# A change to a kernel

A Trainium2 kernel in Tile. Each change is traced through the code before it is run; then its result is given, and at the end why.

## The inputs

From the reference program:

~~~python
D_MODEL = 1024
BATCH = 1
SEQ = 256
DEPTH = 2
PLE_DIM = 256
Q_BLOCK = 128
RNN_WIDTH = 512
RNN_BLOCKS = 8
CONV_WIDTH = 4
LRU_C = 8.0
DSA_HEADS = 8
DSA_HEAD_DIM = 64
IDX_HEADS = 4
IDX_DIM = 64
DSA_TOPK_MAX = 256
MLA_HEADS = 16
MLA_Q_LORA = 512
MLA_KV_LORA = 256
MLA_NOPE = 64
MLA_ROPE = 32
MLA_V = 64
ROPE_BASE = 10000.0
D_FF = 4 * D_MODEL
DN_ALPHA = (2 * DEPTH) ** 0.25
DN_BETA = (8 * DEPTH) ** -0.25
LN_EPS = 1e-5
RMS_EPS = 1e-6
N_EVEN = (DEPTH + 1) // 2
N_ODD = DEPTH // 2
EVEN_SPLITS = (RNN_WIDTH, RNN_WIDTH, DSA_HEADS * DSA_HEAD_DIM, DSA_HEAD_DIM, DSA_HEAD_DIM,
               IDX_HEADS * IDX_DIM, IDX_DIM, IDX_HEADS)
EVEN_IN = sum(EVEN_SPLITS)
EVEN_MIX = RNN_WIDTH + DSA_HEADS * DSA_HEAD_DIM
MLA_DOWN = MLA_Q_LORA + MLA_KV_LORA + MLA_ROPE
MLA_MIX = MLA_HEADS * MLA_V
MIX_WIDTH = D_MODEL // 2
RET_HEAD_DIM = 128
RET_HEADS = MIX_WIDTH // RET_HEAD_DIM
RET_CHUNK = 128
RWKV_HEAD_DIM = 64
RWKV_HEADS = MIX_WIDTH // RWKV_HEAD_DIM
AAA_LORA = 64
def setup_inputs(seed=0):
    out = dict(first_inputs(seed))
    for name, value in second_inputs(seed + 1).items():
        if name != "x":
            out[name + "_2"] = value
    return out
def setup_inputs(seed=0):
    import zlib
    import numpy as np
    out = dict(_drawn_inputs(seed))
    spreads = {}
    factors = {'hy_conv_b': 5.038,
     'hy_ga_b': 8.0,
     'hy_gx_b': 8.0,
     'mla_q_norm': 8.0,
     'mla_kv_norm': 8.0,
     'norm1_g_2': 3.151,
     'norm2_g_2': 3.28,
     'final_norm_g_2': 8.563,
     'b_gate_2': 8.0,
     'ret_gn_g_2': 8.0,
     'rwkv_k_k_2': 32.28,
     'rwkv_k_a_2': 4.115,
     'rwkv_gn_g_2': 31.327,
     'b_router_group_2': 7.672,
     'b_router_expert_2': 14.646}
    for name, (base, spread) in spreads.items():
        noise = np.random.default_rng([zlib.crc32(name.encode()), seed]).standard_normal(out[name].shape)
        drawn = base * np.exp(spread * noise) if base else spread * noise
        out[name] = __import__('jax').numpy.asarray(drawn.astype(out[name].dtype))
    for name, factor in factors.items():
        out[name] = (out[name] * factor).astype(out[name].dtype)
    return out
~~~

## The kernel

This version passes the check below. Parts that the changes do not touch are left out, as marked.

~~~python
# ... lines 1 to 3 stand in the diff
import concourse.bass as bass
import concourse.tile as tile
from concourse import mybir
FT = mybir.dt.float32
FR = mybir.dt.float32r
BF = mybir.dt.bfloat16
I32 = mybir.dt.int32
U32 = mybir.dt.uint32
AF = mybir.ActivationFunctionType
OP = mybir.AluOpType
AX = mybir.AxisListType
ENG = mybir.EngineType
PSUM = bass.MemoryType.PSUM
T = 256
D = 1024
L = 2
ALPHA = 4.0 ** 0.25
NEG = -1.0e30
VECS = [
    ("ln1_g", 16), ("ln1_b", 16), ("ln2_g", 16), ("ln2_b", 16),
    ("hy_conv_w", 16), ("hy_conv_b", 4), ("hy_ga_b", 4), ("hy_gx_b", 4), ("hy_lambda", 4),
    ("mla_q_norm", 4), ("mla_kv_norm", 2),
    ("c_2", 8), ("norm1_g_2", 16), ("norm2_g_2", 16), ("final_norm_g_2", 8),
    ("b_ada_2", 96), ("b_gate_2", 48), ("ret_gn_g_2", 8), ("rwkv_mu_2", 28),
    ("rwkv_w0_2", 8), ("rwkv_a0_2", 8), ("rwkv_k_k_2", 8), ("rwkv_k_a_2", 8),
    ("rwkv_r_k_2", 8), ("rwkv_gn_g_2", 8), ("conv_w_2", 24),
]
VOFF = {}
_o = 0
for _n, _k in VECS:
    VOFF[_n] = (_o, _k)
    _o += _k
# ... lines 36 to 44 left out
def constants():
# ... lines 46 to 76 left out
    return {"con": np.concatenate([c[n] for n, _ in CSIZE], axis=1), "rope": rope.astype(f), "dec": dec, "rel": rel}
# ... lines 78 to 91 left out
def layout(a):
    g = {}
    g["vec"] = np.concatenate(
        [np.asarray(a[n]).reshape(-1, 128) for n, _ in VECS], axis=0).T
    g.update(constants())
# ... lines 97 to 114 left out
    order = [4 * (2 * (rc // 2) + o // 2) + 2 * (rc % 2) + o % 2 for rc in range(4) for o in range(4)]
    r = w[:, order, 64:].reshape(512, 2, 256)
    rot = np.concatenate([w[:, order, 80:], w[:, order, 64:80]], axis=2).reshape(512, 2, 256)
# ... lines 118 to 138 left out
    for n in ("w_exp_gate", "w_exp_up"):
        g[n] = rowwise(a[n + "_2"], 4, 512)[:, :, :, 0]
    g["w_exp_down"] = rowwise(a["w_exp_down_2"], 4, 512)[:, :, 0]
# ... lines 142 to 149 left out
class Prog:
    def __init__(self, ctx, tc, g, out):
        self.tc, self.nc, self.g, self.out = tc, tc.nc, g, out
        nc = self.nc
        self.down = self.ple = self.r = None
        self.sums = None
        self.fine = False
        self.cst = ctx.enter_context(tc.tile_pool(name="cst", bufs=1))
        self.wp = ctx.enter_context(tc.tile_pool(name="wp", bufs=7))
        self.ps = ctx.enter_context(tc.tile_pool(name="ps", bufs=8, space=PSUM))
        self.sm = ctx.enter_context(tc.tile_pool(name="sm", bufs=4))
# ... lines 161 to 164 left out
        w, w1 = (self.wp.tile([128, 2048], FT, name="w", tag="w") for _ in range(2))
# ... lines 166 to 173 left out
    def consts(self):
# ... lines 175 to 181 left out
        for n, m in ((2, 1), (4, 1), (8, 128)):
            self.onesP[n] = self.cst.tile([128, m], FT, name=f"onesP{n}")
            nc.gpsimd.memset(self.onesP[n], 1.0 / (4096 * n))
        self.modc = self.cst.tile([128, L, 48], FT, name="modc")
        self.om = self.cst.tile([128, 28], FT, name="om")
        nc.vector.tensor_scalar(self.om, self.v("rwkv_mu_2", 0, 28), -1.0, 1.0, op0=OP.mult, op1=OP.add)
        self.eps = {}
        for e in (1e-5, 1e-6, 64e-5):
            self.eps[e] = self.cst.tile([128, 1], FT, name=f"eps{len(self.eps)}")
            nc.gpsimd.memset(self.eps[e], e)
        self.ones = self.cst.tile([128, 128], FT, name="ones")
        nc.gpsimd.memset(self.ones, 1.0)
        self.onerow = self.ones[:1]
        self.identb = self.cst.tile([128, 128], BF, name="identb")
        nc.vector.tensor_copy(self.identb, self.ident)
    def enter(self, phase):
        if self.phase == phase:
            return
        self.leave()
        self.phase, self.stack = phase, ExitStack()
        if phase == "dense":
            self.ap = self.rp = self.pool("ap_dense")
            self.sp = self.pool("sp_dense", 3)
            self.slots = {"t4": 16, "t2": 10, "t1": 8}
        elif phase == "mix":
            self.right = ExitStack()
            self.rp = self.pool("rp_mix", right=True)
            self.ap = self.pool("ap_mix")
            self.sp = self.pool("sp_mix", 2)
            self.slots = {"t4": 7, "h4": 4, "r4": 9, "t2": 8, "t1": 6}
        else:
            if not self.ring:
                self.open_ring()
            self.ap = self.rp = self.pool("ap_moe")
            self.ring2 = self.pool("ring2", 3)
            self.slots = {"t4": 4, "t2": 2, "t1": 4}
    def pool(self, name, bufs=1, right=False):
        p = self.tc.tile_pool(name=name, bufs=bufs, reuse_waits="tile", side="right" if right else "left")
        return (self.right if right else self.stack).enter_context(p)
    def open_ring(self):
        if self.right:
            self.right.close()
        self.right = ExitStack()
        self.ring = self.pool("ring", 7, True)
        self.turn = 0
    def leave(self):
        if self.phase:
            self.ada_end()
            self.stack.close()
            if self.phase == "moe":
                self.right.close()
                self.right = self.ring = None
        self.phase = None
    def c(self, n, a=0, b=None):
        o, k = COFF[n]
        return self.con[:, o + a:o + (k if b is None else b)]
    def v(self, n, a, k=1):
        o, _ = VOFF[n]
        return self.vec[:, o + a:o + a + k]
    def ordered(self):
        return self.tc.manual_schedule(engines={ENG.PE, ENG.Activation, ENG.DVE, ENG.Pool})
    def table(self, func, after=None):
        junk = self.sm.tile([128, 1], FT, name="junk", tag="junk", bufs=1)
        e = self.eps[1e-5]
        self.nc.scalar.activation(junk, e if after is None else after, func, bias=e, scale=0.0)
    def bank(self):
        return self.ps.tile([128, 512], FT, name="bank", tag="bank")
    def t4(self, name, dt=FT, tag="t4"):
        pool = self.rp if tag == "r4" else self.ap
        return pool.tile([128, 1024], dt, name=name, tag=tag, bufs=self.slots[tag])
    def t2(self, name, dt=FT):
        return self.rp.tile([128, 512 * 4 // mybir.dt.size(dt)], dt, name=name, tag="t2", bufs=self.slots["t2"])
    def t1(self, name, dt=FT):
        return self.ap.tile([128, 256 * 4 // mybir.dt.size(dt)], dt, name=name, tag="t1", bufs=self.slots["t1"])
    def q4(self, name, dt=FT, tag="t4"):
        return self.t4(name, dt, tag).rearrange("p (c t) -> p c t", c=4)
    def r4(self, name, dt=FT):
        return self.q4(name, dt, "r4")
    def act(self, name, n=8, dt=FT, tag="t4"):
        return Act([self.q4(f"{name}{k}", dt, tag) for k in range(n // 4)])
    @staticmethod
    def halves(t, kc):
        return [t[:, 1024 * h:1024 * h + 1024].rearrange("p (c n) -> p c n", c=kc) for h in range(2)]
    def wload(self, ap, kc, row=0, col=0, n=2):
        t = self.wp.tile([128, 2048], FT, name="w", tag="w")
        self.nc.sync.dma_start(t[:, :1024 * n], ap[row, col][:, :1024 * n])
        return self.halves(t, kc)
    def wsplit(self, src, kc, fresh=False, pool=False):
        nc = self.nc
        h = self.t4("fh", FR) if fresh else self.sp.tile([128, 1024], FR, name="wh", tag="wh")
        hv = h.rearrange("p (c n) -> p c n", c=kc)
        nc.scalar.activation(hv, src, AF.Copy)
        l = self.t4("fl", FR) if fresh else self.sp.tile([128, 1024], FR, name="wl", tag="wl")
        lv = l.rearrange("p (c n) -> p c n", c=kc)
        (nc.gpsimd if fresh or pool else nc.vector).tensor_tensor(lv, src, hv.bitcast(FT), op=OP.subtract)
        return hv, lv
    def split(self, src, h, l):
        self.nc.scalar.activation(h, src, AF.Copy)
        self.nc.vector.tensor_tensor(l, src, h.bitcast(FT), op=OP.subtract)
    def mm3(self, out, wh, wl, wc, xh, xl, kc, x0=0, start=True, stop=True, ks=None):
        te = self.nc.tensor
        for k in ks or range(kc):
            a, b = wh[:, k, wc:wc + 128], wl[:, k, wc:wc + 128]
            te.matmul(out, a, xh[x0 + k], start=start and k == 0, stop=False, skip_group_check=True)
            te.matmul(out, a, xl[x0 + k], start=False, stop=False, skip_group_check=True)
            te.matmul(out, b, xh[x0 + k], start=False, stop=stop and k == kc - 1, skip_group_check=True)
    def gemm(self, *a, **k):
        for _ in self.gemm_steps(*a, **k):
            pass
    def gemm_steps(self, ap, kc, c0, nblk, x, evac, fresh=False, pool=(), first=None):
        tb = 2048 // kc // 128
        xb = max(1, 1024 // kc // 128)
        for j in range(0, nblk, tb):
            nb = min(tb, nblk - j)
            v = first.pop(0) if first else self.wload(ap, kc, 0, c0 * kc // 2048 + j // tb, -(-nb // xb))
# ... lines 297 to 323 left out
    def weave(self, main, side, rate, endless=False):
        res, credit = [None, None], 0.0
        live = True
        while live:
            units = None
            try:
                units = next(main)
# ... lines 331 to 333 left out
            while side and (credit > 0 or not (live or endless)):
                try:
                    credit -= next(side)
# ... lines 337 to 339 left out
    def beside(self, main, side):
        res, need, live = [None, None], 0.0, [True, True]
        while live[0] or live[1]:
            if live[0] and (need <= 0 or not live[1]):
                try:
                    need += next(main)
# ... lines 346 to 349 left out
            elif live[1]:
                try:
                    n = next(side)
# ... lines 353 to 358 left out
    def partial(self, z, n, pre=None):
        nc = self.nc
        ps = self.bank()
# ... lines 362 to 367 left out
        s = self.t1("part")
        nc.vector.tensor_copy(s[:m], ps[:m, :T])
        return s[:m], m
    def rstd_tokens(self, sq, n, eps, fill=lambda n: None, units=0, out=None):
        s, m = self.partial(sq, n)
        fill(units)
        return self.rstd_end(s, m, n, eps, out)
    def rstd_sums(self, sums, n, eps, out=None):
        s = self.t1("part")
        self.nc.vector.tensor_copy(s, sums[:, :T])
        return self.rstd_end(s, 128, n, eps, out)
    def rstd_end(self, s, m, n, eps, out=None):
        nc = self.nc
        ps = self.bank()
        for i in range(2):
            nc.tensor.matmul(ps[:, i:i + 1], s[:, i * 128:(i + 1) * 128], self.onesP[n][:m, :1], start=True, stop=True)
        r = self.sm.tile([128, 2], FT, name="rstd", tag="rstd", bufs=2) if out is None else out
# ... lines 385 to 392 left out
    def rstd(self, sq, n, eps, fill=lambda n: None, units=(0, 0)):
        r = self.by_token(self.rstd_tokens(sq, n, eps, fill, units[0]))
        fill(units[1])
        return r
    def rms(self):
        r, self.r = self.r, None
        if r is None:
            r = self.rstd_tokens(self.squares(self.x), 8, 1e-6)
        return r
    def squares(self, z, tag="t4"):
        o = Act([self.q4("sq", tag=tag) for _ in z.q])
        for a, b in zip(o.q, z.q):
            for h in (0, 2):
                self.nc.scalar.activation(a[:, h:h + 2], b[:, h:h + 2], AF.Square)
        return o
    def bc(self, r):
        return r[:, None, :].to_broadcast([128, 4, T])
    def layer_norm(self, z, gname, bname, i, y, h=None, l=None, fill=lambda n: None, n=(0, 0, 0, 0), pre=None, post=None):
        nc = self.nc
        with self.ordered():
# ... lines 413 to 417 left out
            sq = Act([self.q4("sq") for _ in z.q])
# ... lines 419 to 436 left out
            if h is None:
                self.r = self.rstd_tokens(sq, 8, 1e-6, lambda n: (self.ada_take(), fill(n)), n[4])
# ... lines 439 to 441 left out
    def start(self):
        nc = self.nc
        self.xh, self.xl = self.act("xh", 8, FR), self.act("xl", 8, FR)
# ... lines 445 to 450 left out
    def softmax_pair(self, lg, n, scale, hs=2):
        nc = self.nc
        mx = self.sm.tile([128, 4], FT, name="mx", tag="mx", bufs=4)
        nc.vector.tensor_reduce(mx[:, :hs], lg, axis=AX.X, op=OP.max)
        nc.vector.tensor_scalar(mx[:, :hs], mx[:, :hs], -scale, None, op0=OP.mult)
        p = (self.t1 if hs * n <= T else self.t2)("pr")[:, :hs * n].rearrange("p (h n) -> p h n", h=hs)
        sm = self.sm.tile([128, 4], FT, name="smx", tag="smx", bufs=4)
# ... lines 458 to 464 left out
    def pv_pair(self, p0, p1, v, outh, outl):
# ... lines 466 to 473 left out
        ta = self.t2("pta").rearrange("p (u t) -> p u t", u=2)
        nc.vector.tensor_copy(ta, a)
        tb = self.t1("ptb").rearrange("p (u t) -> p u t", u=2)
# ... lines 477 to 487 left out
    def hy_index(self, iq, ikv, vt, mask):
        nc = self.nc
        ps = self.bank()
# ... lines 491 to 496 left out
        for i in range(2):
            n = 128 * (i + 1)
            isc = self.t1("isc")
            ps = [self.bank().rearrange("p (u t) -> p u t", u=2) for _ in range(2)]
# ... lines 501 to 506 left out
            for u in range(2):
                r = self.t2("rl").rearrange("p (u t) -> p u t", u=2)
                nc.scalar.activation(r[:, :, :n], ps[u][:, :, :n], AF.Relu)
                rl.append(r)
# ... lines 511 to 518 left out
            c3 = self.t1("c3")[:, :128]
# ... lines 520 to 522 left out
            for k in range(8):
                if k % 2 == 0:
                    yield
                m8 = self.sm.tile([128, 8], FT, name="m8", tag="m8", bufs=2)
# ... lines 527 to 530 left out
            mb = self.t1("mb", BF)
            nc.vector.tensor_copy(mb[:, :n], isc[:, :n])
            mask.append(mb)
    def hy_recurrent(self, xr, gy, mh, ml):
# ... lines 535 to 543 left out
        for wn, bn in (("hy_ga_w", "hy_ga_b"), ("hy_gx_w", "hy_gx_b")):
            w = self.t2(wn).rearrange("p (c d) -> p c d", c=4)
# ... lines 546 to 553 left out
            sg.append(o)
        ra, ix = sg
        sc = self.sm.tile([128, 8, 4], FT, name="lam", tag="lam", bufs=1)
# ... lines 557 to 586 left out
    def hy_attention(self, qq, kk, slp, rel, mask, vt, mh, ml):
        nc = self.nc
        def logits(hq):
            pr = {}
            for i in range(2):
                n = 128 * (i + 1)
                lg = [self.bank().rearrange("p (u t) -> p u t", u=2) for _ in range(2)]
# ... lines 594 to 622 left out
    def hybrid(self):
# ... lines 624 to 626 left out
        kk = self.t1("kk")
# ... lines 628 to 646 left out
        for _ in range(2):
            next(steps)
        self.consts()
        for _ in range(2):
            next(steps)
        vt = self.t1("vt")[:, :136].rearrange("p (i c) -> p i c", i=2)
# ... lines 653 to 655 left out
        rel = self.t1("rel", BF)[:, :T]
        relf = self.t1("relf")
        nc.scalar.dma_start(relf, g["rel"])
        nc.vector.tensor_copy(rel, relf)
        slp = self.t2("slp", BF).rearrange("p (h t) -> p h t", h=8)
        for h in range(8):
            nc.vector.tensor_scalar(slp[:, h], self.identb, 8.0 * 2.0 ** -(h + 1), None, op0=OP.mult)
        mh, ml = self.act("mh", 8, FR), self.act("ml", 8, FR)
# ... lines 664 to 669 left out
    def mla_start(self):
        dn = self.act("dn")
        self.down = dn, self.gemm_steps(self.g["mla_w_down"], 8, 0, 8, (self.xh, self.xl), self.to_act(dn), True)
        next(self.down[1])
    def mla(self):
        nc, g = self.nc, self.g
        rope = self.t2("rope").rearrange("p (c t) -> p c t", c=2)
        nc.scalar.dma_start(rope, g["rope"])
        cos, sin = rope[:, 0], rope[:, 1]
        if not self.down:
            self.mla_start()
            next(self.down[1])
        dn, down = self.down
        part = {}
        self.ada_end()
        for _ in range(3):
            next(down)
        self.weave(self.mla_norm(part, "mla_kv_norm", dn, 0, 2), down, 1.0)
        kr = self.t1("kr")
# ... lines 689 to 726 left out
        mh, ml = self.act("mh", 8, FR), self.act("ml", 8, FR)
        czb = self.t1("czb", BF)[:, :128]
        nc.vector.tensor_copy(czb, self.c("cz"))
        up = self.gemm_steps(g["mla_w_uq"], 4, 0, 16, part["mla_q_norm"], evac)
        for _ in range(8):
            next(up)
        def side():
            yield from up
            yield from self.ada_side()
        def logits(hq):
            pr = {}
            for i in range(2):
                n = 128 * (i + 1)
                qs = slice(i * 128, (i + 1) * 128)
                lg = [self.bank().rearrange("p (u t) -> p u t", u=2) for _ in range(2)]
# ... lines 742 to 761 left out
        def attention():
            last = None
            for hq in range(5):
                if hq == 2:
                    for _ in up:
# ... lines 767 to 780 left out
    def mla_norm(self, part, name, dn, c0, n):
# ... lines 782 to 788 left out
        h, l = self.q4("lh", FR), self.q4("ll", FR)
# ... lines 790 to 801 left out
    def mix_out(self, w, m):
        nc = self.nc
        def evac(j, n, ps):
            xs = self.x.two(j, n)
            nc.vector.scalar_tensor_tensor(xs, xs, ALPHA, ps[:, :n * T], op0=OP.mult, op1=OP.add)
        for k, _ in enumerate(self.gemm_steps(w, 8, 0, 8, m, evac)):
            if k == 1:
                self.ple_parts()
    def ple_load(self, i):
        pt = self.t2("pt").rearrange("p (c t) -> p c t", c=2)
        self.nc.scalar.dma_start(pt, self.g["pT"][i].rearrange("p (c t) -> p c t", c=2))
        self.ple = i, pt
    def ple_parts(self):
        i, pt = self.ple
        pth = self.t2("pth", FR).rearrange("p (c t) -> p c t", c=2)
        ptl = self.t2("ptl", FR).rearrange("p (c t) -> p c t", c=2)
# ... lines 818 to 820 left out
        for half in w:
            h, l = (self.t4("pw", FR).rearrange("p (c n) -> p c n", c=2) for _ in range(2))
            self.split(half, h, l)
            ws.append((h, l))
        self.ple = ws, (Act([pth]), Act([ptl]))
    def ple_units(self, sums):
        ws, x = self.ple
        self.ple = None
        for j in range(8):
            if j % 2 == 0:
                sums.append(self.bank())
            self.mm3(sums[-1][:, j % 2 * T:(j % 2 + 1) * T], *ws[j // 4], j % 4 * 128, *x, 2)
            yield
    def mlp(self, i):
        nc, g = self.nc, self.g
        h, hh, hl = self.act("h"), self.act("hh", 8, FR), self.act("hl", 8, FR)
# ... lines 837 to 841 left out
        def fill(n):
            for _ in range(n):
                next(units, None)
        def first(q):
            rh, rl = self.act("rh", 8, FR), self.act("rl", 8, FR)
            def evac(j, n, ps):
                r = self.t2("sg")
# ... lines 849 to 856 left out
        ahead = first(0)
        self.layer_norm(self.x, "ln1_g", "ln1_b", i, h, hh, hl, fill, (1, 5, 1, 1), lambda: next(ahead[2]))
        fill(8)
        e = self.act("e")
        for k, ps in enumerate(sums):
            nc.scalar.activation(e.two(2 * k), ps, AF.Copy)
        xs = self.x.two
        def evac_g(j, n, ps):
            s = self.t2("sg")
            nc.scalar.activation(s[:, :n * T], ps[:, :n * T], AF.Sigmoid)
            nc.vector.tensor_tensor(e.two(j, n), e.two(j, n), s[:, :n * T], op=OP.mult)
            nc.vector.scalar_tensor_tensor(xs(j, n), h.two(j, n), ALPHA, e.two(j, n), op0=OP.mult, op1=OP.add)
        acc = [self.bank() for _ in range(4)]
# ... lines 870 to 878 left out
        for q in range(4):
            rh, rl, steps = first(q) if q else ahead
            if done:
                for _ in range(2):
                    next(steps)
                second(*done)
            for _ in steps:
# ... lines 886 to 889 left out
        for j in range(4):
            nc.vector.tensor_tensor(xs(2 * j, 2), xs(2 * j, 2), acc[j], op=OP.add)
        if i == 0:
            self.xh, self.xl = self.act("xh", 8, FR), self.act("xl", 8, FR)
            self.layer_norm(self.x, "ln2_g", "ln2_b", i, self.x, self.xh, self.xl, self.ada_fill, (1, 5, 2, 3), self.mla_start,
                            lambda: next(self.down[1]))
# ... lines 896 to 909 left out
    def setup_second(self):
# ... lines 911 to 922 left out
        pi = self.t1("pi", I32)
        nc.sync.dma_start(pi, self.g["pos"].to_broadcast([128, T]))
        ang = self.t1("ang")
# ... lines 926 to 928 left out
        for j in (0, 1):
            k = self.t1("turns")
# ... lines 931 to 934 left out
            r = self.t1("angr")
# ... lines 936 to 962 left out
    def ada_fill(self, n):
        for _ in range(n):
            next(self.ada_gen, None)
    def ada_take(self):
        self.ada_end()
        if self.ada_sums:
            self.ada_fill(self.ada_done % 1 != 0)
            first, ps = self.ada_sums
            r = self.t1("adr")
# ... lines 972 to 974 left out
    def ada_end(self):
        if self.ada_last:
# ... lines 977 to 982 left out
            b, _ = VOFF["b_ada_2"]
            two = lambda a: a.rearrange("p (s u) -> p s u", u=2)
            self.nc.vector.tensor_tensor(two(self.modc.rearrange("p l j -> p (l j)")[:, o]),
# ... lines 986 to 992 left out
    def ada_side(self):
        while True:
            self.ada_fill(2)
            yield 0.5
    def mod_gain(self, l, which):
        m = self.modc[:, l, which * 24:which * 24 + 24]
        gn = self.sm.tile([128, 8], FT, name="gn", tag="gn", bufs=2)
# ... lines 1000 to 1002 left out
    def rms_split(self, l, r, h, lo):
        nc = self.nc
        gn, m = self.mod_gain(l, 0)
        for k in range(9):
            if k < 8:
                y = self.t1("rmy")
# ... lines 1009 to 1014 left out
    def head_rstd(self, sq, ones, nh, eps, units, scale=1.0, clamp=None):
        nc = self.nc
        ps = self.bank()
        for c in range(4):
            nc.tensor.matmul(ps[32 * c:32 * c + 32, :T], ones[:, 0:128:4], sq[:, c], start=True, stop=True)
        r = self.t1("hr")
# ... lines 1021 to 1027 left out
        out = [self.bank().rearrange("p (c t) -> p c t", c=2) for _ in range(2)]
# ... lines 1029 to 1035 left out
    def head_mean(self, y, ones):
        out = [self.bank().rearrange("p (c t) -> p c t", c=2) for _ in range(2)]
# ... lines 1038 to 1040 left out
    def head_norm(self, y, ones, nh, scale, eps, units, tag="t4"):
# ... lines 1042 to 1052 left out
    def rwkv(self, l, x):
# ... lines 1054 to 1057 left out
        dst[12], dst[13] = self.t1("wa"), self.t1("gd")
# ... lines 1059 to 1065 left out
        for k, _ in enumerate(self.gemm_steps(g["w_in"][l], 8, 2048, 14, x, evac, True)):
# ... lines 1067 to 1071 left out
        lora = self.t2("lora")
        sc.dma_start(lora, g["lora"][l])
        glora = self.t2("glora")
# ... lines 1075 to 1077 left out
        pb = [[self.bank() for _ in range(2)] for _ in range(2)]
# ... lines 1079 to 1123 left out
        be, et = av, pi
# ... lines 1125 to 1132 left out
        pend = self.sm.tile([128, 4, 4], FT, name="pend", tag="pend", bufs=1)
# ... lines 1134 to 1149 left out
    def rwkv_chunks(self, b, kr, be, et, vv, pend, Y):
# ... lines 1151 to 1157 left out
        bvk = v5(self.t4("bvk", tag="r4"))
        tok = []
        for src in (None, be, et, vv):
# ... lines 1161 to 1168 left out
            else:
                tok.append(v4(self.t2("tok")))
                sc.activation(tok[-1], ps, AF.Copy)
        tb, tE, tv = tok
        gab = []
        for src in (be, et):
            ps = [v4(self.bank()) for _ in range(2)]
# ... lines 1176 to 1183 left out
            o = v5(self.t4("gab", tag="r4"))
# ... lines 1185 to 1187 left out
            gab.append(o)
# ... lines 1189 to 1200 left out
        X, XT = P8(self.t2("X")), P8(self.t2("XT"))
# ... lines 1202 to 1206 left out
        for lev in range(1, 5):
            t = each(lambda n, p: (gaf[p, n, :64], X[p, n]))
            tm = P8(self.t2("tm"))
# ... lines 1210 to 1216 left out
        ps = P8(self.bank())
# ... lines 1218 to 1220 left out
        tm = P8(self.t2("tm"))
# ... lines 1222 to 1224 left out
        ps = P8(self.bank())
# ... lines 1226 to 1237 left out
        nw = v5(self.t4("nw", tag="r4"))
# ... lines 1239 to 1246 left out
        def bypar(skip, *fns):
            out = []
            for par in range(2):
# ... lines 1250 to 1258 left out
                out.append(ps)
# ... lines 1260 to 1266 left out
        N0 = cht(self.t2("N0"))
# ... lines 1268 to 1271 left out
        MT = cht(self.t2("MT"))
# ... lines 1273 to 1277 left out
        RT = cht(self.t2("RT"))
# ... lines 1279 to 1289 left out
        for c in range(1, 4):
# ... lines 1291 to 1298 left out
            if c < 3:
                Z2 = self.t1("Z")[:, :128].rearrange("p (h t) -> p h t", h=2)
# ... lines 1301 to 1305 left out
    def parts(self, y, tag="t4"):
        h, l = self.q4("yh", FR, tag), self.q4("yl", FR, tag)
        self.split(y, h, l)
        return Act([h]), Act([l])
    def retention(self, l, x):
# ... lines 1311 to 1317 left out
        def rotate(t, b):
            s = t[:, 2 * b:2 * b + 2]
            r = self.t2("rot").rearrange("p (c t) -> p c t", c=2)
# ... lines 1321 to 1325 left out
        vt = self.t4("rvt").rearrange("p (i c) -> p i c", i=2)
        ps = [self.bank() for _ in range(2)]
# ... lines 1328 to 1346 left out
    def retain(self, l, q, k, vt, sg):
# ... lines 1348 to 1353 left out
        def weights(h):
            s0 = self.bank()
            te.matmul(s0[:, :T], k[:, h, :128], q[:, h], start=True, stop=True)
            te.matmul(s0[:, T:T + 128], k[:, h, 128:], q[:, h, 128:], start=True, stop=True)
            p.append(self.t2("rp"))
            ve.tensor_tensor(p[h][:, :T], s0[:, :T], dec[:, h], op=OP.mult)
            ve.tensor_tensor(p[h][:, T:T + 128], s0[:, T:T + 128], dec[:, h, :128], op=OP.mult)
        weights(0)
        for h in range(4):
            if h < 3:
                weights(h + 1)
# ... lines 1365 to 1398 left out
    def router(self, l):
        nc = self.nc
        gn, m = self.mod_gain(l, 1)
        ps = self.bank()
# ... lines 1403 to 1405 left out
        cr = self.sm.tile([128, 40], FT, name="cr", tag="cr", bufs=1)
# ... lines 1407 to 1409 left out
    def route_sums(self, l, j):
# ... lines 1411 to 1414 left out
        sq = [self.t1("rsq") for _ in range(2)]
# ... lines 1416 to 1423 left out
    def route_logits(self):
# ... lines 1425 to 1427 left out
        s, w = self.t1("part"), self.t1("lgt")
        ve.tensor_copy(w, lg[:, :T])
        ve.tensor_copy(s, sums[:, :T])
        ps = self.bank()
# ... lines 1432 to 1436 left out
        r = self.sm.tile([128, 2], FT, name="rstd", tag="rstd", bufs=2)
# ... lines 1438 to 1440 left out
    def route(self, pv, cr, r):
        nc = self.nc
        te, ve = nc.tensor, nc.vector
        sm = lambda name, *sh, dt=FT: self.sm.tile([128, *sh], dt, name=name, tag=name, bufs=1)
# ... lines 1445 to 1468 left out
        posm = sm("posm", 2, 32)
# ... lines 1470 to 1473 left out
        ps = self.bank()
# ... lines 1475 to 1479 left out
        ve.scalar_tensor_tensor(posm, pv, 1.0, mm, op0=OP.add, op1=OP.mult)
        ve.tensor_scalar(posm, posm, -1.0, None, op0=OP.add)
        return posm, (o12, mm, *parts)
    def route_exp(self, lg, m8, e8):
        ve, sc = self.nc.vector, self.nc.scalar
        sm = lambda name, *sh: self.sm.tile([128, *sh], FT, name=name, tag=name, bufs=1)
# ... lines 1486 to 1492 left out
    def route_weights(self, o12, mm, nm, w12, x4):
        nc = self.nc
        te, ve = nc.tensor, nc.vector
        sm = lambda name, *sh, dt=FT: self.sm.tile([128, *sh], dt, name=name, tag=name, bufs=1)
        wt, pg = sm("wt", 2, 32), sm("pg", 2)
# ... lines 1498 to 1501 left out
        for i in range(2):
            ve.tensor_scalar(wt[:, i], o12[:, i, 0], w12[:, i, 0:1], None, op0=OP.mult)
            ve.scalar_tensor_tensor(wt[:, i], o12[:, i, 1], w12[:, i, 1:2], wt[:, i], op0=OP.mult, op1=OP.add)
        pn = self.bank()[:, :32]
        te.matmul(pn, self.onesb, mm[:, 0], start=True, stop=False)
        te.matmul(pn, self.onesb, mm[:, 1], start=False, stop=True)
        most = sm("most", 1)
        ve.tensor_reduce(most, pn, axis=AX.X, op=OP.max)
        mi = sm("mosti", 1, dt=I32)
        ve.tensor_copy(mi, most)
        return wt, mi
    def xtile(self):
        t = self.turn % (7 + 7 + 3)
        self.turn += 1
        if t < 7:
            return self.ring.tile([128, 2048], FT, name="xw", tag="xw")
        if t < 7 + 7:
            return self.wp.tile([128, 2048], FT, name="w", tag="w")
        return self.ring2.tile([128, 2048], FT, name="xw2", tag="xw2")
    def xload(self, ap):
        half = []
        for h in range(2):
            t = self.xtile()
            self.nc.sync.dma_start(t, ap[h])
            half.append(t.rearrange("p (c n) -> p c n", n=512))
        return half
    @staticmethod
    def rows(half):
        return lambda k: half[k // 4][:, k % 4]
    def choice(self, woh):
        nc = self.nc
        pc = self.bank()
        for i in range(2):
            nc.tensor.transpose(pc[:, i * 128:(i + 1) * 128], woh(i), self.ident)
        s = self.t1("cs")
        w = self.sm.tile([128, 1], FT, name="sw", tag="sw", bufs=8)
        nc.scalar.activation(s, pc[:, :T], AF.Copy, accum_out=w)
        ct = self.t1("ct", FR)
        nc.vector.tensor_scalar(ct, s, 0.0, None, op0=OP.not_equal)
        return ct, w
    def expert_in(self, ps, o, xk, w):
        for k in range(8):
            for h in range(2):
                self.nc.tensor.matmul(ps[64 * h:64 * h + 64, o:o + 256], xk(k), w(k)[:, h * 256:(h + 1) * 256],
                                      start=k == 0 and o == 0, stop=k == 7, skip_group_check=True)
    def expert_act(self, ps, sw):
        nc = self.nc
        s = self.t1("es")
        nc.scalar.activation(s, ps[:, :256], AF.Silu)
        m = self.t1("em")
        nc.vector.scalar_tensor_tensor(m, s, sw, ps[:, 256:], op0=OP.mult, op1=OP.mult)
        pt = self.bank()
        for b in range(2):
            nc.tensor.transpose(pt[:, b * 128:(b + 1) * 128], m[:, b * 128:(b + 1) * 128], self.ident)
        ht = self.t1("eh")
        nc.vector.tensor_copy(ht, pt[:, :256])
        return ht
    def expert_out(self, ht, wd, combine=None, add=None):
        nc = self.nc
        py = self.bank()
        pv = py.rearrange("p (f n) -> p f n", f=2)
        y = self.t4("ey", FR)
        yv = y.rearrange("p (f c n) -> p f c n", f=2, c=2)
        def out(c, f):
            p = pv[64 * c:64 * c + 64, f]
            nc.scalar.activation(yv[:64, f, c], p, AF.Copy)
            nc.vector.tensor_tensor(yv[64:, f, c], p, yv[:64, f, c].bitcast(FT), op=OP.subtract)
        for f in range(2):
            for n in range(4):
                h, b = n // 2, n % 2
                if combine and f and n == 2:
                    combine(y, 0)
                for c in range(2):
                    nc.tensor.matmul(pv[64 * c:64 * c + 64, f], ht[:, b * 128 + h * 64:b * 128 + h * 64 + 64],
                                     wd[f][:, 2 * h + b, c * 256:(c + 1) * 256], start=n == 0 and f == 0, stop=n == 3,
                                     skip_group_check=True)
            if combine:
                if f:
                    add(0)
                for c in range(2):
                    out(c, f)
        if combine:
            combine(y, 1)
            add(1)
        else:
            for c in range(2):
                out(c, slice(0, 2))
        return y
    def moe(self, l):
        nc, g = self.nc, self.g
# ... lines 1592 to 1600 left out
        def modulate(out, src, k):
# ... lines 1602 to 1605 left out
        def onehot(eg):
            oh = self.t2("oh", FR).rearrange("p (i e s) -> p i e s", i=2, e=G)
            es = slice(eg * G, eg * G + G)
            for i in range(2):
                ve.tensor_tensor(oh[:, i], posm[:, i, es, None].to_broadcast([128, G, 64]),
                                 io[:, None, :].to_broadcast([128, G, 64]), op=OP.is_equal)
            return oh
        def weighted(eg, oh):
            woh = self.t4("woh").rearrange("p (i e c s) -> p i e c s", i=2, e=G, c=2)
            es = slice(eg * G, eg * G + G)
            for i in range(2):
                for c in range(2):
                    nc.gpsimd.tensor_tensor(woh[:, i, :, c], oh[:, i].bitcast(FT),
                                            wt[:, i, es, None].to_broadcast([128, G, 64]), op=OP.mult)
            return [lambda i, e=e: woh[:, i, e].rearrange("p c s -> p (c s)") for e in range(G)]
        def gather(oh, parts):
            xg = [self.t4("xg").rearrange("p (k s) -> p k s", k=4) for _ in range(2)]
            pss = {}
            for n, ks in enumerate(parts):
                for k2, part in ks:
                    if k2 not in pss:
                        pss[k2] = self.bank().rearrange("p (k s) -> p k s", k=2)
                    for u in range(2):
                        k = 2 * k2 + u
                        for i in range(2):
                            te.matmul(pss[k2][:, u], tok[i][part][:, k * 128:(k + 1) * 128],
                                      oh[:, i].rearrange("p e s -> p (e s)"), start=part == u == i == 0,
                                      stop=part == i == 1, skip_group_check=True)
                    if part:
                        for u in range(2):
                            k = 2 * k2 + u
                            modulate(xg[k // 4][:, k % 4], pss[k2][:, u], k)
            return xg
        with self.ordered():
            self.table(AF.Sqrt, self.x[5][:, :1])
            self.route_sums(l, 6)
            logits, r = self.route_logits()
            self.enter("moe")
            tok = [[self.ap.tile([128, 1024], FR, name=f"tok{i}{k}", tag=f"tok{i}{k}") for k in range(2)]
                   for i in range(2)]
            full = self.t4("full")
            xt = []
            for b in range(2):
                for i in range(2):
                    ps = self.bank()
                    for k in range(4):
                        te.transpose(ps[:, k * 128:(k + 1) * 128], self.x[4 * b + k][:, i * 128:(i + 1) * 128],
                                     self.ident)
                    xt.append((ps, r[:, i:i + 1], *(t[:, b * 512:(b + 1) * 512] for t in tok[i]), full[:, i * 512:(i + 1) * 512]))
            self.ada_fill(2)
            for ps, ri, h, lo, f in xt:
                sc.activation(h, ps, AF.Copy, scale=ri)
            for ps, ri, h, lo, f in xt[:2]:
                sc.activation(f, ps, AF.Copy, scale=ri)
                nc.gpsimd.tensor_tensor(lo, f, h.bitcast(FT), op=OP.subtract)
            self.ada_take()
            posm, chosen = self.route(logits, cr, r)
            oh = onehot(0)
            for ps, ri, h, lo, f in xt[2:]:
                ve.scalar_tensor_tensor(lo, ps, ri, h.bitcast(FT), op0=OP.mult, op1=OP.subtract)
            xg = gather(oh, [[(k2, part) for k2 in range(4)] for part in range(2)])
# ... lines 1667 to 1672 stand in the diff
                if e:
                    oh = onehot(e // G)
# ... lines 1675 to 1699 stand in the diff
            def combine(y, f):
                for j in range(4 * f, 4 * f + 4):
                    self.combine(acc, j, y, state[1], False, True)
            def add(f):
                for j in range(4 * f, 4 * f + 4):
                    ve.scalar_tensor_tensor(self.x[j], acc[j // 2][:, (j % 2) * T:(j % 2 + 1) * T], gate[:, j:j + 1],
                                            self.x[j], op0=OP.mult, op1=OP.add)
                    if j % 4 == 0:
                        sq[f] = self.q4("rsq")
                    sc.activation(sq[f][:, j % 4], self.x[j], AF.Square)
                    if f:
                        for k in (j - 4, j):
                            te.matmul(sums[32 * (j % 4):32 * (j % 4) + 32, :T], self.ones[:, :32],
                                      sq[k // 4][:, k % 4], start=k < 4, stop=k >= 4)
# ... lines 1714 to 1720 stand in the diff
        if not stop:
            self.tc.keep_in_program_order(ins)
    def crowded(self, l, tok, posm, wt, most, gate, modulate):
# ... lines 1724 to 1730 stand in the diff
                wts = []
                for n in ("w_exp_gate", "w_exp_up", "w_exp_down"):
                    half = []
                    for h in range(2):
                        w = self.ring.tile([128, 2048], FT, name="xw", tag="xw").rearrange("p (c n) -> p c n", c=4)
                        rows = g[n][l, bass.ds(e, 1), h]
                        nc.sync.dma_start(w, rows.rearrange("e p (c n) -> p (e c) n", c=4))
                        half.append(w)
                    wts.append(half)
                sel = self.sm.tile([128, 32], FT, name="xsel", tag="xsel", bufs=1)
                ve.tensor_scalar(sel, self.c("io")[:, :32], ev, None, op0=OP.is_equal)
                pe = self.sm.tile([128, 2, 2, 32], FT, name="xpe", tag="xpe", bufs=1)
                for k, src in enumerate((posm, wt)):
                    ve.tensor_tensor(pe[:, k], src, sel[:, None, :].to_broadcast([128, 2, 32]), op=OP.mult)
                pw = self.sm.tile([128, 2, 2], FT, name="xpw", tag="xpw", bufs=1)
                ve.tensor_reduce(pw, pe, axis=AX.X, op=OP.add)
                ve.tensor_scalar(ev, ev, 1.0, None, op0=OP.add)
                for b in range(1, T // 64):
                    ve.tensor_scalar(pw[:, 0], pw[:, 0], -64.0, None, op0=OP.add)
                    oh = self.t1("xoh", FR)[:, :128].rearrange("p (i s) -> p i s", i=2)
                    woh = self.t1("xwoh").rearrange("p (i s) -> p i s", i=2)
                    for i in range(2):
                        ve.tensor_scalar(oh[:, i], self.c("io"), pw[:, 0, i:i + 1], None, op0=OP.is_equal)
                        for c in range(2):
                            ve.tensor_scalar(woh[:, i, 64 * c:64 * c + 64], oh[:, i].bitcast(FT), pw[:, 1, i:i + 1],
                                             None, op0=OP.mult)
                    xg = self.t2("xxg").rearrange("p (k s) -> p k s", k=8)
                    ps = self.bank().rearrange("p (k s) -> p k s", k=8)
                    for k in range(8):
                        n = 0
                        for i in range(2):
                            for part in tok[i]:
                                te.matmul(ps[:, k], part[:, k * 128:(k + 1) * 128], oh[:, i], start=n == 0, stop=n == 3)
                                n += 1
                    for k in range(8):
                        modulate(xg[:, k], ps[:, k], k)
                    ct, sw = self.choice(lambda i: woh[:, i])
                    ps = self.bank()
                    for o in range(2):
                        self.expert_in(ps, o * 256, lambda k: xg[:, k], self.rows(wts[o]))
                    y = self.expert_out(self.expert_act(ps, sw), wts[2])
                    for j in range(0, 8, 2):
                        ps = self.bank()
                        for u in range(2):
                            te.matmul(ps[:, u * T:(u + 1) * T], y[:, (j + u) * 128:(j + u + 1) * 128], ct,
                                      start=True, stop=True)
# ... lines 1777 to 1783 stand in the diff
            r = self.by_token(self.rms())
            for k in range(8):
                nc.vector.scalar_tensor_tensor(self.x[k], self.x[k], self.v("final_norm_g_2", k), r,
                                               op0=OP.mult, op1=OP.mult)
    def mix(self, l):
        nc, g = self.nc, self.g
        with self.ordered():
            r = self.rms()
            self.enter("mix")
            x = hh, hl = self.act("hh", 8, FR, "h4"), self.act("hl", 8, FR, "h4")
            steps = self.rwkv(l, x)
            next(steps)
            r = self.by_token(r)
            self.ada_fill(2)
            self.rms_split(l, r, hh, hl)
            next(steps)
        merged = self.act("merged")
        def gate(i):
            gt = self.act("gt")
            def evac(j, n, ps):
                for u in range(n):
                    nc.scalar.activation(gt[j + u], ps[:, u * T:(u + 1) * T], AF.Sigmoid,
                                         bias=self.v("b_gate_2", l * 24 + i * 8 + j + u), scale=1.0)
            yield from self.gemm_steps(g["w_gate"][l], 8, i * 1024, 8, x, evac)
            return gt
        def branch(i, y, gt, first):
            def evac(j, n, ps):
                t = gt.two(j, n)
                if first:
                    nc.vector.tensor_tensor(merged.two(j, n), t, ps[:, :n * T], op=OP.mult)
                else:
                    nc.vector.tensor_tensor(t, t, ps[:, :n * T], op=OP.mult)
                    nc.gpsimd.tensor_tensor(merged.two(j, n), merged.two(j, n), t, op=OP.add)
            yield from self.gemm_steps(g["w_branch"][l, i], 4, 0, 8, y, evac)
        def rest():
            y2 = yield from self.conv(l, x)
            yield from branch(2, y2, (yield from gate(2)), True)
            y0, g0 = yield from self.beside((yield from self.retention(l, x)), gate(0))
            yield from branch(0, y0, g0, False)
            return (yield from gate(1))
        def first():
            for n in range(1000):
                try:
                    units = next(steps)
# ... lines 1828 to 1837 left out
        for _ in branch(1, y1, g1, False):
            pass
        self.ada_until(24 * l + 23)
        mh, ml = self.act("mh", 8, FR), self.act("ml", 8, FR)
# ... lines 1842 to 1844 left out
        gate1 = self.modc[:, l, 16:24]
# ... lines 1846 to 1877 left out
def kernel(**inputs):
    import concourse.bacc as _bacc
    from concourse.bass_utils import run_bass_kernel_spmd as _run
# ... lines 1881 to 1891 left out
~~~

## The check

Each version is built for the chip and then run in the instruction-level simulator with its race detector on. The run must end, and the outputs must be finite and agree with the reference within bounds. A version can fail by a data race, a semaphore race, a deadlock, NaN or inf, wrong values, a read of memory that it has not written, or a refusal by the build. The simulator fills memory that was never written with NaN and refuses most reads of bytes that still belong to an earlier tile. Tile gives a tile its slot at its first write; tiles of one tag take their slots in the order in which the code first writes them, while other ready work may be reordered; a deadlock over slots is found when the kernel is built. The race detector takes semaphore waits and drains, with what follows from them, as order. Queue order serves between TensorE's matmuls and transposes, except in the row-tile case below; on another engine it does not order a compute instruction's write after an earlier compute instruction's read, whatever the distance. It also counts as data races, when nothing orders them, two engines on one PSUM bank and 32-partition quadrant, reads included; two matmuls from different row tiles of one tiling mode into one bank and quadrant; and two Pool instructions in which different Q7 cores both read or both write the same 16 partitions, the cores being counted from each operand's start partition. A wait on an engine's compute instruction covers its earlier compute instructions. Most reads of SBUF or PSUM bytes last written under another tensor's name are refused, padding included.

## Change 1, to the kernel above

~~~diff
--- before.py
+++ after.py
@@ -1,3 +1,4 @@
+import itertools
 import math
 from contextlib import ExitStack
 import numpy as np
@@ -1667,6 +1668,20 @@
         self.ada_end()
         wt, most = self.route_weights(*chosen)
         acc = [self.bank() for _ in range(4)]
+        gate = self.modc[:, l, 40:48]
+        order = []
+        for e in range(32):
+            down = [("down", e - 1)] if e else []
+            order += [("gate", e), *down, ("up", e)] if e < 31 else [("gate", e), ("up", e), *down]
+        order = iter(order + [("down", 31)])
+        ahead = []
+        def load():
+            n, e = next(order)
+            ahead.append(self.xload(g["w_exp_" + n][l, e]))
+        def weights():
+            if not ahead:
+                load()
+            return ahead.pop(0)
         state = None
         for e in range(32):
             if e % G == 0:
@@ -1675,25 +1690,24 @@
                     xg = gather(oh, [[(k2, part)] for k2 in range(4) for part in range(2)])
                 wohs = weighted(e // G, oh)
             xs = lambda k, xg=xg, a=e % G * 64: xg[k // 4][:, k % 4, a:a + 64]
-            wg = self.rows(self.xload(g["w_exp_gate"][l, e]))
             ps = self.bank()
-            self.expert_in(ps, 0, xs, wg)
+            self.expert_in(ps, 0, xs, self.rows(weights()))
             if e == 31:
-                wu = self.rows(self.xload(g["w_exp_up"][l, e]))
-                self.expert_in(ps, 256, xs, wu)
+                self.expert_in(ps, 256, xs, self.rows(weights()))
             if state:
-                wd = self.xload(g["w_exp_down"][l, e - 1])
-                y = self.expert_out(state[0], wd)
+                y = self.expert_out(state[0], weights())
             if e < 31:
-                wu = self.rows(self.xload(g["w_exp_up"][l, e]))
-                self.expert_in(ps, 256, xs, wu)
+                self.expert_in(ps, 256, xs, self.rows(weights()))
             if state:
                 for j in range(8):
                     self.combine(acc, j, y, state[1], e == 1)
+            if e == 9:
+                while self.turn % 17:
+                    load()
+                self.crowded(l, tok, posm, wt, most, gate, modulate)
             ct, sw = self.choice(wohs[e % G])
             state = self.expert_act(ps, sw), ct
-        gate = self.modc[:, l, 40:48]
-        wd = self.xload(g["w_exp_down"][l, 31])
+        wd = weights()
         with self.ordered():
             self.table(AF.Sqrt, state[0][:, :1])
             sums, sq = self.bank(), {}
@@ -1714,7 +1728,6 @@
             self.expert_out(state[0], wd, combine, add)
             self.r = self.rstd_sums(sums, 8, 1e-6)
         self.router_parts = None
-        self.crowded(l, tok, posm, wt, most, gate, modulate)
     def combine(self, acc, j, y, ct, start, stop=False):
         ins = self.nc.tensor.matmul(acc[j // 2][:, (j % 2) * T:(j % 2 + 1) * T], y[:, j * 128:(j + 1) * 128], ct,
                                     start=start and j % 2 == 0, stop=stop, skip_group_check=True)
@@ -1724,7 +1737,13 @@
         nc, g, tc = self.nc, self.g, self.tc
         te, ve, sc = nc.tensor, nc.vector, nc.scalar
         n = nc.values_load(most[0:1, 0:1], min_val=0, max_val=T)
-        with tc.If(n > 64, preferred_fallthrough_block=False):
+        bank, t1, t1r = (itertools.cycle(v) for v in (
+            [self.bank() for _ in range(3)], [self.t1("few") for _ in range(2)], [self.t1("few", FR) for _ in range(2)]))
+        t2, t4 = self.t2("xxg"), self.t4("xey", FR)
+        few = {"bank": lambda: next(bank), "t1": lambda name, dt=FT: next(t1 if dt == FT else t1r),
+               "t2": lambda name: t2, "t4": lambda name, dt: t4}
+        self.__dict__.update(few)
+        with tc.If(n > 64):
             ev = self.sm.tile([128, 1], FT, name="ev", tag="ev", bufs=1)
             ve.memset(ev, 0.0)
             with tc.For_i(0, 32, 1) as e:
@@ -1777,7 +1796,8 @@
                         for u in range(2):
                             ve.scalar_tensor_tensor(self.x[j + u], ps[:, u * T:(u + 1) * T], gate[:, j + u:j + u + 1],
                                                     self.x[j + u], op0=OP.mult, op1=OP.add)
-            self.rstd_tokens(self.squares(self.x), 8, 1e-6, out=self.r)
+        for n_ in few:
+            del self.__dict__[n_]
     def final(self):
         nc = self.nc
         with self.ordered():
~~~

### Trace

1. The hunks, in order.
- Import of `itertools`.
- `gate` moves up; `order`, `ahead`, `load`, `weights` are added. Tags: "xw" (`ring`, 7 slots), "w" (`wp`, 7), "xw2" (`ring2`, 3), counter `self.turn`.
- The expert loop takes weights through `weights()`. At `e == 9` it prefetches until `self.turn % 17 == 0`, then calls `crowded`.
- `wd = weights()` for the last down matrix.
- The call of `crowded` at the end of `moe` is removed.
- `crowded` allocates, before the `If`, 3 "bank" tiles, 4 "t1", 1 "t2", 1 "t4", and overrides `bank`, `t1`, `t2`, `t4` to cycle through them. `preferred_fallthrough_block=False` is dropped.
- The `rstd_tokens(self.squares(self.x) ...)` inside the `If` is removed; the overrides are deleted.

2. Does `order` match the consumption? e=0: gate0, up0. e=1: the loop calls `expert_in` (gate1), `expert_out` (down0), `expert_in` (up1); `order` has gate1, down0, up1. e=31: gate31, up31, down30 in both. Last comes down31. `ahead.pop(0)` is first in, first out, so each consumer gets its own matrix.

3. The prefetch. Each load is two `xtile` calls. After the up load of e=9: 2 + 9·3 = 29 loads, 58 tiles. `open_ring` sets `self.turn = 0`; where else it is called is left out. From 0: 58 % 17 = 7, and the loop steps 60, 62, 64, 66, 68 = 4·17, five loads: gate10, down9, up10, gate11, down10. Turns 58..67 have residues 7..16: seven "w" tiles and three "xw2" tiles, exactly 7 and 3 slots, no "xw". The seven "xw" slots hold turns 51..57, all read by matmuls written before `crowded`. The body needs 3·2 = 6 "xw" tiles, which fit in 7. The previous holders of the "w" and "xw2" slots (turns 41..50) are consumed too. No weight deadlock from this start value. A start with earlier `xtile` calls is not shown.

4. PSUM count at the `If`. Live across it: `acc` (4 banks, accumulating until e=31) and `ps` of e=9, read by `expert_act` after `crowded`. That is 5. `py` of `expert_out` was read by its `out` calls before. Three cycled banks bring the total to 8 of `bufs=8`. It fits with nothing spare; the three are last used in the block and free for `pc` in the following `choice`.

5. Are the written-bits of `acc` and `ps` disturbed? The Trainium skill, PSUM, states that `first_mm` clears bits only in the bank of its output. The body writes only the three cycled tiles, and live tiles do not share a bank. `acc` continues with `start=False` on intact bits.

6. Bank cycle in one b trip, banks B0..B2. b=1: gather B0, `pc` B1, expert `ps` B2, `pt` B0, `py` B1, combines B2, B0, B1, B2: nine calls, so each b starts at B0. `pt` overwrites B0 after `modulate` read it. `py` overwrites B1 after `activation(s, pc...)`. The first combine overwrites B2 after `expert_act` read it, and B1 is reused after `out` read `py`. Each is a write after read on one tile, which Tile tracks. The first matmul of each use of a bank has a start flag on each of its quadrants or is a transpose: `start=k == 0 and o == 0` per half h, `start=n == 0 and f == 0` per c, each on its own two quadrants. No live value is overwritten.

7. Small tile cycle. FT calls per b: `xwoh` A0, `cs` A1, `es` A0, `em` A1, `eh` A0: five calls, so b=2 starts at A1, b=3 at A0. `woh` is dead after the transposes in `choice`, before `es` writes A0. `m` (A1) is computed from `s` (A0), distinct tiles. `ht` overwrites A0 after `s` was read. In b=2 `woh` is A1, and `ht` of b=1 is dead. FR calls: `xoh` R0, `ct` R1, steady; `ct` lives to the combines and `oh` is R0. Signatures: `t2("xxg")`, `t4("ey", FR)`, `t1(name, FR)` all match the lambdas. Each tile is written before it is read in every trip.

8. "t1" slots in phase moe: `"t1": 4`. The four `few` tiles need all four. Live before: `state = (ht, ct)` of e=8. `ht` is read by `expert_out` at e=9, `ct` by `combine` at e=9, both written before `crowded`. `choice` for e=9 comes after. So all four slots can be released first. `modulate` (lines 1602 to 1605) is left out; what it allocates is not seen.

9. "t4" slots: 4. `xg` is two tiles, `woh` one, both live through the group. `oh` has 512 columns = 2·G·64, so G = 4; e=9 lies in group 8..11, and `xg`, `woh` are read at e=10, 11. `y` of e=8 is released after the combines, giving `xey` the fourth slot. The removed `squares` would have needed two more. "t2", 2 slots: `oh` of group 2 is already read by `gather` and `weighted`; `xxg` finds a slot. All fit.

10. `sm` tags. "sw" has 8 slots; three per body trip. `ev`, `xsel`, `xpe`, `xpw` are used only in the block.

11. Values. The body adds `ps·gate` into `self.x` at e=9 rather than at the end. Who reads `x` later? `gather` reads `tok`, formed before. `add(f)` adds `acc·gate` to `x`, squares it and feeds `sums`, so `self.r` includes the crowded share, and the removed `rstd_tokens` is not needed. Addition order changes only rounding. `gate` reads `modc` after `ada_end()`, which precedes it; `most`, `wt` come from `route_weights` above the loop.

12. Tiles created outside the `If` but first written inside. The slot comes at the first write, inside the block, after the releases of steps 4, 8 and 9, which depend only on instructions written before it. When the branch is not taken, nothing outside reads them. The block is scheduled as a unit; could work written after it take a slot first? Tiles of one tag are first written in code order, so `pc`, `cs`, later `y` and "xw" tiles come after the `few` tiles. How the builder releases tiles across a conditional loop is not printed, and the Trainium skill does not say.

13. Weighing. No printed line yields a fault: order, slot counts and cycles all close, each pool at exact capacity. The riskiest new access is the three cycled banks beside live `acc` and `ps`, closed by `[self.bank() for _ in range(3)]` against 8 slots, with `while self.turn % 17` keeping the ring free. The remaining risk is a slot deadlock or refusal at build around the `If`. The forecast is a pass.

Verdict before the run: it passes the check (chance of passing: 66 in 100).

### Result

The version passed the check. It also gave the right result on a Trainium2 chip.

## Why change 1 passed

A near version deadlocked:

~~~text
DeadlockException: Deadlock detected!
Tile bank_13283 (needed by I-13238, BassTileConditionalBlock from kernel.py::1739) is waiting for a slot of tag 'bank' (without tag= or offset=, a tile's tag is its name) of pool 'ps' (bufs=8); only 4 of that tag's slots are held (by bank_12201, bank_12202, bank_12203, bank_12204), but this control-flow block can't start until as many are free as its body uses.
Tile w_13969 (needed by I-13970, InstDMACopy from kernel.py::1525) is waiting for a slot of tag 'w' (without tag= or offset=, a tile's tag is its name) of pool 'wp' (bufs=7); all of that tag's slots are held by w_13204, w_13206, w_13208, w_13210, w_13212, w_13214, w_13216.
[cut]
~~~

From that version to this one (the hunks that bear on the fault; 6 others are left out):

~~~diff
--- before.py
+++ after.py
@@ -1684,8 +1685,4 @@
         state = None
         for e in range(32):
-            if e == 10:
-                while self.turn % 17:
-                    load()
-                self.crowded(l, tok, posm, wt, most, gate, modulate)
             if e % G == 0:
                 if e:
@@ -1705,4 +1702,8 @@
                 for j in range(8):
                     self.combine(acc, j, y, state[1], e == 1)
+            if e == 9:
+                while self.turn % 17:
+                    load()
+                self.crowded(l, tok, posm, wt, most, gate, modulate)
             ct, sw = self.choice(wohs[e % G])
             state = self.expert_act(ps, sw), ct
@@ -1737,4 +1738,10 @@
         te, ve, sc = nc.tensor, nc.vector, nc.scalar
         n = nc.values_load(most[0:1, 0:1], min_val=0, max_val=T)
+        bank, t1, t1r = (itertools.cycle(v) for v in (
+            [self.bank() for _ in range(3)], [self.t1("few") for _ in range(2)], [self.t1("few", FR) for _ in range(2)]))
+        t2, t4 = self.t2("xxg"), self.t4("xey", FR)
+        few = {"bank": lambda: next(bank), "t1": lambda name, dt=FT: next(t1 if dt == FT else t1r),
+               "t2": lambda name: t2, "t4": lambda name, dt: t4}
+        self.__dict__.update(few)
         with tc.If(n > 64):
             ev = self.sm.tile([128, 1], FT, name="ev", tag="ev", bufs=1)
~~~

The tightest place is the PSUM pool `ps` (`bufs=8`) at `tc.If(n > 64)`, which now runs in the middle of the expert loop. The four `acc` banks and the `ps` bank of e=9 are live there, so three slots are left.

The deciding rule comes from the near version's message: a control-flow block "can't start until as many are free as its body uses". There `crowded` was called under `if e == 10:` and its body called `self.bank()` directly: gather, `pc`, expert `ps`, `pt`, `py` and four combines, 9 tiles per b and 27 over b=1..3. Four slots were held, likely by `acc`, and these are released only after matmuls written later than the block. The four free slots were not enough and the build deadlocked. The wait of `w_13969` on tag 'w' likely follows, its seven holders being prefetched weights read after the block.

The passing version closes this with `[self.bank() for _ in range(3)]` under `itertools.cycle`, installed by `self.__dict__.update(few)`. The block then uses three fixed tiles, 4 + 1 + 3 = 8, and within each b trip no bank is rewritten before its last read. In the kernel before the change the plain `self.bank()` calls were safe because `crowded` ran after `add` had read `acc`.

The trace in hindsight. The forecast was right. Step 4 decided it: 4 + 1 + 3 = 8 banks, with steps 6 and 7 showing the cycles overwrite nothing live. One remark in step 13 is false: "each pool at exact capacity" holds for "bank", "t1" and "t4", but by steps 3, 9 and 10 the body takes 6 of 7 "xw" slots, one of two "t2" slots and three of eight "sw" slots; the forecast does not depend on it. The counts hold: 29 loads, 58 tiles, 68 = 4·17, nine bank calls and five FT calls per b. Step 3 rested on `self.turn` starting at 0, step 8 on the left-out `modulate`, step 9 on G = 4 inferred from the shape of `oh`, and step 12 on unprinted builder behaviour. The pass shows that no slot deadlock or refusal arose around the `If`; it does not print those values. Whether the test's inputs take the branch `n > 64` is not shown.

To carry over. When a `tc.If` block is moved to a point where accumulators or prefetched tiles are still live, count per tag the slots held across the block against the slots that tiles first written in its body use, since the block starts only when that many are free. If the body cycles through a few tiles made beforehand, walk the cycle to see that none is rewritten before its last read.
